# A change to a kernel

A Trainium2 kernel in Tile. Each change is traced through the code before it is run; then its result is given, and at the end why.

## The inputs

From the reference program:

~~~python
D_MODEL = 1024
BATCH = 1
SEQ = 1024
DEPTH = 1
CONV_DIM = D_MODEL
CONV_KERNEL = 31
SSM_EXPAND = 2
SSM_DIM = SSM_EXPAND * D_MODEL
SSM_HEAD_DIM = 64
SSM_HEADS = SSM_DIM // SSM_HEAD_DIM
SSM_GROUPS = 4
SSM_STATE = 128
SSM_CONV = 4
SSM_CHUNK = 128
SSM_BC = 2 * SSM_GROUPS * SSM_STATE
FFN_DIM = 2816
FFN_CONV = 3
DN_ALPHA = (2 * DEPTH) ** 0.25
DN_BETA = (8 * DEPTH) ** -0.25
LN_EPS = 1e-5
RMS_EPS = 1e-5
IN_SIZES = (2 * CONV_DIM, SSM_DIM, SSM_DIM + SSM_BC, SSM_HEADS, D_MODEL, D_MODEL)
IN_DIM = sum(IN_SIZES)
kernel_name = "hybrid_conformer_ssd_deepnorm"
_drawn_inputs = setup_inputs
def setup_inputs(seed: int = 0) -> dict:
    key = jax.random.key(seed)
    ks = jax.random.split(key, 32)
    f32 = jnp.float32
    nrm = lambda k, shape, s: (jax.random.normal(k, shape, f32) * s).astype(f32)
    gain = lambda k, shape: 1.0 + 0.05 * jax.random.normal(k, shape, f32)
    small = lambda k, shape: 0.02 * jax.random.normal(k, shape, f32)
    dt0 = jnp.exp(jax.random.uniform(ks[12], (DEPTH, SSM_HEADS), f32)
                  * (math.log(0.1) - math.log(0.001)) + math.log(0.001))
    return {
        "x": jax.random.normal(ks[0], (BATCH, SEQ, D_MODEL), f32),
        "ln_in_g": gain(ks[1], (D_MODEL,)),
        "ln_in_b": small(ks[2], (D_MODEL,)),
        "w_in": nrm(ks[3], (DEPTH, D_MODEL, IN_DIM), D_MODEL ** -0.5),
        "conv_dw_w": nrm(ks[4], (DEPTH, CONV_KERNEL, CONV_DIM), CONV_KERNEL ** -0.5),
        "conv_dw_b": small(ks[5], (DEPTH, CONV_DIM)),
        "conv_ln_g": gain(ks[6], (DEPTH, CONV_DIM)),
        "conv_ln_b": small(ks[7], (DEPTH, CONV_DIM)),
        "w_conv_out": nrm(ks[8], (DEPTH, CONV_DIM, D_MODEL), DN_BETA * CONV_DIM ** -0.5),
        "ssm_conv_w": nrm(ks[9], (DEPTH, SSM_CONV, SSM_DIM + SSM_BC), SSM_CONV ** -0.5),
        "ssm_conv_b": small(ks[10], (DEPTH, SSM_DIM + SSM_BC)),
        "ssm_dt_bias": dt0 + jnp.log(-jnp.expm1(-dt0)),
        "ssm_a_log": jnp.log(jax.random.uniform(ks[13], (DEPTH, SSM_HEADS), f32, 1.0, 16.0)),
        "ssm_d": gain(ks[14], (DEPTH, SSM_HEADS)),
        "ssm_norm_w": gain(ks[15], (DEPTH, SSM_DIM)),
        "w_ssm_out": nrm(ks[16], (DEPTH, SSM_DIM, D_MODEL), DN_BETA * SSM_DIM ** -0.5),
        "w_o": nrm(ks[17], (DEPTH, D_MODEL, D_MODEL), DN_BETA * D_MODEL ** -0.5),
        "ln1_g": gain(ks[18], (DEPTH, D_MODEL)),
        "ln1_b": small(ks[19], (DEPTH, D_MODEL)),
        "w_ffn_up": nrm(ks[20], (DEPTH, D_MODEL, 2 * FFN_DIM), DN_BETA * D_MODEL ** -0.5),
        "ffn_dw_w": nrm(ks[21], (DEPTH, FFN_CONV, 2 * FFN_DIM), FFN_CONV ** -0.5),
        "ffn_dw_b": small(ks[22], (DEPTH, 2 * FFN_DIM)),
        "w_ffn_down": nrm(ks[23], (DEPTH, FFN_DIM, D_MODEL), DN_BETA * FFN_DIM ** -0.5),
        "ln2_g": gain(ks[24], (DEPTH, D_MODEL)),
        "ln2_b": small(ks[25], (DEPTH, D_MODEL)),
    }
def setup_inputs(seed=0):
    import zlib
    import numpy as np
    out = dict(_drawn_inputs(seed))
    spreads = {}
    factors = {'ln_in_b': 2.68,
     'conv_dw_b': 8.0,
     'conv_ln_g': 8.0,
     'conv_ln_b': 43.425,
     'ssm_conv_b': 8.0,
     'ssm_d': 8.0,
     'ssm_norm_w': 6.706,
     'ln1_b': 2.833,
     'ffn_dw_b': 8.0,
     'ln2_b': 2.812}
    for name, (base, spread) in spreads.items():
        noise = np.random.default_rng([zlib.crc32(name.encode()), seed]).standard_normal(out[name].shape)
        drawn = base * np.exp(spread * noise) if base else spread * noise
        out[name] = __import__('jax').numpy.asarray(drawn.astype(out[name].dtype))
    for name, factor in factors.items():
        out[name] = (out[name] * factor).astype(out[name].dtype)
    return out
~~~

## The kernel

This version passes the check below. Parts that the changes do not touch are left out, as marked.

~~~python
from contextlib import ExitStack
import concourse.bass as bass
import concourse.tile as tile
from concourse import mybir
from concourse.masks import make_identity, make_lower_triangular, make_upper_triangular
from concourse._compat import with_exitstack
F32 = mybir.dt.float32
F32R = mybir.dt.float32r
AF = mybir.ActivationFunctionType
ALU = mybir.AluOpType
AX = mybir.AxisListType
PSUM = bass.MemoryType.PSUM
DRAM = bass.MemoryType.DRAM
P = 128
D = 1024
T = 1024
HALF = 512
KD = D // P
FF = 2816
NF = FF // P
KC = 31
HEADS = 32
GROUPS = 4
# ... lines 24 to 29 stand in the diff
PC_LG = PC_CB + 8
PC_LB = PC_LG + 8
PC_SW = PC_LB + 8
PC_SB = PC_SW + 24 * 4
PC_FW = PC_SB + 24
PC_FB = PC_FW + 44 * 3
PC_SD = PC_FB + 44
PC_NW = PC_SD + 16
PC_N = PC_NW + 16
RW_ING, RW_INB, RW_1G, RW_1B, RW_2G, RW_2B = (i * D for i in range(6))
RW_AL = 6 * D
RW_N = RW_AL + HEADS
CT_A, CT_G, CT_X, CT_B, CT_C, CT_GA, CT_GB, CT_Z = 0, 8, 16, 32, 36, 40, 48, 56
# ... lines 43 to 47 left out
def kernel_body(
    ctx: ExitStack,
    tc: tile.TileContext,
    x: bass.AP,
    wcol: bass.AP,
# ... lines 53 to 63 left out
):
    nc = tc.nc
    V, A, G, TE, SY = nc.vector, nc.scalar, nc.gpsimd, nc.tensor, nc.sync
    def pool(name, bufs=1, **kw):
        return tc.tile_pool(name=name, bufs=bufs, reuse_waits="tile", **kw)
    const = ctx.enter_context(tc.tile_pool(name="const", bufs=1))
    big = ctx.enter_context(tc.tile_pool(name="big", bufs=4))
    wst = ctx.enter_context(tc.tile_pool(name="wst", bufs=3))
    wsp = ctx.enter_context(tc.tile_pool(name="wsp", bufs=3))
    dram = ctx.enter_context(tc.tile_pool(name="scr", bufs=1, space=DRAM))
# ... lines 74 to 76 left out
    def bank(which):
        n_ps[0] += 1
        pl, tag = (pacc, "acc") if which else (psm, "sm")
        return pl.tile([P, 512], F32, tag=tag, name=f"{tag}{n_ps[0]}")
# ... lines 81 to 98 left out
    pc = const.tile([P, PC_N + 80], F32, name="pc")
    a_log = statep.tile([P, HEADS], F32, name="a_log")
    u_halo = statep.tile([P, 24, 3], F32, name="u_halo")
    G.memset(u_halo, 0.0)
# ... lines 103 to 106 left out
    h_scr = [dram.tile([HALF, D], F32, name=f"h_scr{i}") for i in range(2)]
    hT_scr = dram.tile([P, KD, HALF], F32, name="hT_scr")
    m_scr = [dram.tile([8, P, HALF], F32, name=f"m_scr{i}") for i in range(2)]
    h1_scr = dram.tile([T, D], F32, name="h1_scr")
    first_scr = [dram.tile([2, P, HALF], F32, name=f"first_scr{j}") for j in range(NF)]
    NK = NF // 2
    b11_scr = [dram.tile([P, HALF], F32, name=f"b11_scr{k}") for k in range(NK)]
    t1_scr = [dram.tile([P, HALF], F32, name=f"t1_scr{k}") for k in range(NK)]
    b2_scr, t32_scr = (
        [dram.tile([P, T], F32, name=f"{n}_scr{k}") for k in range(NK)] for n in ("b2", "t32")
    )
    acs_scr = [dram.tile([P, P], F32, name=f"acs_scr{i}") for i in range(2)]
    nrm_scr = [dram.tile([4, P], F32, name=f"nrm_scr{i}") for i in range(2 * GROUPS)]
    c_scr = [dram.tile([8, P, HALF], F32, name=f"c_scr{i}") for i in range(2)]
    g_scr = [dram.tile([8, P, HALF], F32, name=f"g_scr{i}") for i in range(2)]
    low_scr = {
        ct: dram.tile([P, D], F32, name=f"low_scr{ct}")
        for ct in range(CT_X, CT_N)
        if not CT_GB <= ct < CT_Z
# ... lines 126 to 133 stand in the diff
        with tc.high_priority(offset=4000):
            st = wst.tile([P, D], F32, tag="st", name=f"st_{name}")
            SY.dma_start(st, src)
            w = wsp.tile([P, 2, D], F32R, tag="w", name=f"w_{name}")
            casts.append(A.copy(w[:, 0, :], st))
            if kept is not None:
                SY.dma_start(w[:, 1, :].bitcast(F32), kept)
            else:
                los.append(
                    sub.tensor_tensor(
                        out=w[:, 1, :], in0=st, in1=w[:, 0, :].bitcast(F32), op=ALU.subtract
                    )
                )
            if keep is not None:
                SY.dma_start(keep, w[:, 1, :].bitcast(F32))
        return w
    def col_weights(hh, ct, sub=V):
        scr = low_scr.get(ct)
        return weights(
            wcol[ct], f"c{hh}_{ct}", None if hh else scr, scr if hh else None, sub
        )
    def issue_after(later, earlier):
        tc.add_manual_dep(
            later.ins,
            earlier.ins.name,
            mybir.DependencyInfo(mybir.DependencyClass.NoSync, mybir.DependencyReason.DATA),
            reason="issue order",
        )
    def big_tile(name):
        return Parts(big.tile([P, KD, HALF], F32R, tag="big", name=f"{name}_{i}") for i in "hl")
    def mm3(ps, wa, xa, start, stop, more=False):
        TE.matmul(ps, wa(0), xa(0), start=start, stop=False, skip_group_check=more)
        TE.matmul(ps, wa(0), xa(1), start=False, stop=False, skip_group_check=more)
        TE.matmul(ps, wa(1), xa(0), start=False, stop=stop, skip_group_check=more)
    def project(ps, w, xs):
        for k in range(KD):
            mm3(
                ps,
                lambda i: w[:, i, k * P : (k + 1) * P],
                lambda i: xs[:, i, k, :],
                k == 0,
                k == KD - 1,
            )
# ... lines 177 to 193 left out
    def row(pl, start, n, name, tag=None, eng=SY):
# ... lines 195 to 198 left out
        return V.bn_stats(out=st[:, q, :], in_=t[:, q * 512 : (q + 1) * 512])
    def ln_stats(pl, tiles, name, sts=None, keep=None):
# ... lines 201 to 206 left out
        for i, t in enumerate(tiles):
            if sts:
                st = sts[i]
            else:
                st = pl.tile([P, 2, 6], F32, tag="ln_st", bufs=2, name=f"st_{name}{i}")
                for q in range(2):
                    part = ln_part(pl, t, st, q)
# ... lines 214 to 221 left out
        V.reciprocal(out=rs, in_=rs)
# ... lines 223 to 232 left out
        with tc.high_priority(offset=6000):
# ... lines 234 to 237 left out
    in_order, parts_of, offs, aggrs, lows = [], [], [], [], []
# ... lines 239 to 246 left out
    def ln_in_first(pl, gb, fs):
        hT = big_tile("hT0")
        if True:
# ... lines 250 to 259 left out
            for pair in range(2):
                with tc.high_priority(offset=3500 if pair else 6000):
# ... lines 262 to 297 left out
                    for low in range(2):
                        for k in range(KD):
                            src = pts[k // 2][:, k % 2, :]
# ... lines 301 to 315 left out
                    for q in range(0, KD, 4):
                        lo = V.tensor_tensor(
# ... lines 318 to 323 left out
        return hT
    def second_input(pl):
        hT = big_tile("hT1")
        for k in range(0, KD, 2):
            f = pl.tile([P, 2, HALF], F32, tag="f", bufs=3, name=f"f1_{k}")
            SY.dma_start(f, hT_scr[:, k : k + 2, :])
            A.copy(hT[:, 0, k : k + 2, :], f)
            V.tensor_tensor(
                out=hT[:, 1, k : k + 2, :],
                in0=f,
                in1=hT[:, 0, k : k + 2, :].bitcast(F32),
                op=ALU.subtract,
            )
        return hT
    def residual_rows(pl, hh):
        gb = [pl.tile([P, D], F32, tag="f", bufs=3 - hh, name=f"in{hh}_{i}") for i in range(2)]
        for i in range(2):
            G.dma_start(gb[i], gin[i])
        for t in range(4):
            mv, rstd = in_norms[4 * hh + t]
            ts = slice(hh * HALF + t * P, hh * HALF + (t + 1) * P)
            xt = pl.tile([P, D], F32, tag="r", bufs=2 - hh, name=f"r{hh}_{t}")
            G.dma_start(xt, x[ts, :])
            for step in ln_apply(xt, mv, rstd, 0, *gb):
                issue_after(step, los[-1])
            G.dma_start(h_scr[hh][t * P : (t + 1) * P, :], xt)
    def time_steps(hh, ps, dtc, work, by_head):
        A.activation(out=dtc, in_=ps, func=AF.Identity, bias=pc[:, PC_DTB : PC_DTB + 1])
        pt = bank(0)
        for c in range(4):
            TE.matmul(
                pt[:, c * HEADS : (c + 1) * HEADS],
                dtc[:, c * P : (c + 1) * P],
                quads,
                start=True,
                stop=True,
# ... lines 360 to 362 left out
        v, s, s2, q, a = (work[:, i * n : (i + 1) * n] for i in range(5))
        ea = work[:, 5 * n : 6 * n + HEADS]
# ... lines 365 to 367 left out
        A.activation(out=e, in_=v, func=AF.Abs)
        A.activation(out=ea, in_=ea, func=AF.Exp, scale=-1.0)
        V.tensor_scalar_add(s, e, 2.0)
        V.reciprocal(out=s, in_=s)
# ... lines 372 to 380 left out
        V.scalar_tensor_tensor(out=q, in0=q, scalar=1.0, in1=s, op0=ALU.add, op1=ALU.mult)
        V.tensor_scalar_max(v, v, 0.0)
        V.scalar_tensor_tensor(out=dtv, in0=q, scalar=2.0, in1=v, op0=ALU.mult, op1=ALU.add)
# ... lines 384 to 408 left out
        A.activation(out=ev, in_=pe[:, : 2 * n], func=AF.Exp)
        V.tensor_mul(wds, dtv, edc[:, 0].rearrange("p c h -> p (c h)"))
    def column(hh, hT, ct):
        ps = bank(1)
        project(ps, col_weights(hh, ct), hT)
        return ps
    def dt_columns(hh, hT, behind=None):
        with tc.high_priority(offset=4000):
            st = wst.tile([P, D], F32, tag="st", name=f"st_dt{hh}")
            dt_w = st[:, : KD * HEADS].rearrange("p (k h) -> p k h", k=KD)
            SY.dma_start(dt_w, wdt)
        ps = bank(1)
# ... lines 421 to 435 left out
    def first_columns(hh, hT, cts):
        if hh:
            return [dt_columns(hh, hT)] + [column(hh, hT, ct) for ct in cts]
        ws = [col_weights(hh, ct, sub) for ct, sub in zip(cts, (G, G, V))]
        _, root, hi, lo, lo_2, root_2, root_3 = in_order[:7]
        issue_after(casts[0], root)
        for part in parts_of[4:8]:
            issue_after(part, hi)
        for aggr in aggrs[2:4]:
            issue_after(los[2], aggr)
        issue_after(lo, los[2])
        issue_after(root_2, lows[3])
        for low in lows[4:8]:
            issue_after(low, root_3)
        issue_after(lo_2, offs[0])
        pss = [bank(1) for _ in cts]
        for q in range(2):
            ts = slice(q * 256, (q + 1) * 256)
            for n, (i, j) in enumerate(((0, 0), (1, 0), (0, 1))):
                steps = [(k, o) for k in range(KD) for o in range(3)]
                for k, o in steps if n != 1 else sorted(steps, key=lambda s: s[1]):
                    mm = TE.matmul(
                        pss[o][:, ts],
                        ws[o][:, i, k * P : (k + 1) * P],
                        hT[:, j, k, ts],
                        start=n == 0 and k == 0,
                        stop=n == 2 and k == KD - 1,
                    )
        return [dt_columns(hh, hT, mm)] + pss
    def conv4(pl, hh, ps, j, o=None, kept=None):
        u = pl.tile([P, HALF + 3], F32, tag="u", bufs=3, name=f"u{hh}_{j}")
        if o is None:
            o = pl.tile([P, HALF], F32, tag="xbc", bufs=4, name=f"xbc{hh}_{j}")
        wc = PC_SW + j * 4
        if kept is None:
            A.copy(u[:, 3:], ps)
        else:
            SY.dma_start(u[:, 3:], kept)
            ps = u[:, 3:]
        A.copy(u[:, :3], u_halo[:, j, :])
        A.activation(out=o, in_=ps, func=AF.Identity, scale=pc[:, wc + 3 : wc + 4])
        for k in range(3):
            V.scalar_tensor_tensor(
                out=o,
                in0=u[:, k : k + HALF],
                scalar=pc[:, wc + k : wc + k + 1],
                in1=o,
                op0=ALU.mult,
                op1=ALU.add,
            )
        if hh == 0:
# ... lines 487 to 506 stand in the diff
                in1=c,
# ... lines 508 to 515 stand in the diff
            silu = A.activation(
                out=zs[:, i, :], in_=column(hh, hT, CT_Z + 4 * g + i), func=AF.Silu
            )
            if g and i:
                issue_after(silu, exps[-1])
        return zs
    held = []
    def ssd_group(pl, hh, g, xT, BT, CT, zs):
# ... lines 524 to 529 left out
        ssum = pl.tile([P, HALF], F32, tag="ssum", name=f"ssum{hh}_{g}")
        for c in range(4):
            nm = f"{hh}_{g}_{c}"
            cs = slice(c * P, (c + 1) * P)
            first = hh == 0 and c == 0
# ... lines 535 to 537 left out
            SY.dma_start(
# ... lines 539 to 549 left out
            for h in range(8):
                A.activation(
# ... lines 552 to 554 left out
                    scale=-1.0,
                    bias=acs[:, c, 8 * g + h : 8 * g + h + 1],
# ... lines 557 to 564 left out
            cbm = pl.tile([P, P], F32, tag="cbm", name=f"cbm{nm}")
# ... lines 566 to 579 left out
            for i in range(4):
                pair = [(2 * i + k, py[k * HP : (k + 1) * HP, i * P : (i + 1) * P]) for k in (0, 1)]
                for h, o in pair:
                    TE.matmul(o, xs[:, h * HP : (h + 1) * HP], m[:, h, :], start=True, stop=first)
                if not first:
# ... lines 585 to 588 left out
            if not last:
                pn = bank(0)
                TE.matmul(pn, bt, xsd, start=True, stop=True)
                if first:
# ... lines 593 to 598 left out
            for i in range(4):
                k = PC_SD + 4 * g + i
                skip = V.scalar_tensor_tensor(
                    out=xT[:, i, cs],
                    in0=xT[:, i, cs],
                    scalar=pc[:, k : k + 1],
                    in1=py[:, i * P : (i + 1) * P],
# ... lines 606 to 611 stand in the diff
            sq = pl.tile([P, 4, P], F32, tag="sq", name=f"sq{nm}")
            A.activation(out=sq, in_=xT[:, :, cs], func=AF.Square)
            V.tensor_add(sq[:, 0:2], sq[:, 0:2], sq[:, 2:4])
            V.tensor_add(ssum[:, cs], sq[:, 0], sq[:, 1])
        def scaled():
            rstd = pl.tile([P, HALF], F32, tag="rstd", name=f"rstd{hh}_{g}")
            rows = pl.tile([P, P], F32, tag="rows", name=f"rows{hh}_{g}")
            pv = bank(0)
# ... lines 620 to 628 left out
            A.activation(out=rows, in_=pv[:, :P], func=AF.Sqrt, bias=eps, scale=1.0 / HALF)
            V.reciprocal(out=rows, in_=rows)
            scr = nrm_scr[hh * GROUPS + g]
            G.dma_start(scr, rows.rearrange("(j r) l -> j r l", j=4)[:, 0, :])
            G.dma_start(rstd, scr.rearrange("j l -> (j l)").partition_broadcast(P))
            for i in range(4):
# ... lines 635 to 643 left out
                held.append(by_row)
        def parts(yT):
            ks = slice((g % 2) * 4, (g % 2) * 4 + 4)
            hi, lo = yT[:, 0, ks], yT[:, 1, ks]
            for n in (slice(0, 2), slice(2, 4)):
                A.copy(hi[:, n], xT[:, n])
# ... lines 650 to 653 left out
    def ssm_out_first(pl, hh, yT):
        for j in range(8):
            w = weights(wssm[j, 0], f"so{hh}_{j}")
            ps = bank(1)
            project(ps, w, yT)
            y = pl.tile([P, HALF], F32, tag="ya", bufs=2, name=f"ya{hh}_{j}")
            A.copy(y, ps)
            SY.dma_start(y_scr[hh][j], y)
    def gate_first(pl, hh, hT, js):
        for j in js:
            pg = bank(1)
            project(pg, col_weights(hh, CT_GA + j), hT)
            ga = pl.tile([P, HALF], F32, tag="ya", bufs=2, name=f"gt{hh}_{j}")
            A.activation(out=ga, in_=pg, func=AF.Sigmoid)
            SY.dma_start(g_scr[hh][j], ga)
    def keep_first(pl, qp, pre):
        fs = [qp.tile([P, HALF], F32, tag="first", bufs=3, name=f"pre{i}") for i in range(4)]
        for i, ps in enumerate(pre[1:]):
            A.copy(fs[i], ps)
            A.dma_start(pre_scr[i], fs[i])
        work = pl.tile([P, 4, 2 * P], F32, tag="t2", name="sp0")
        by_head = pl.tile([P, P], F32, name="sp_rows0")
        time_steps(0, pre[0], fs[3], work.rearrange("p k t -> p (k t)"), by_head)
    def mixers(hh, hT):
        pre = first_columns(hh, hT, (CT_B, CT_C, CT_X)) if hh else None
        with pool(f"mixers{hh}") as pl:
            if hh:
                time_steps(
                    hh,
                    pre[0],
                    *(
                        pl.tile([P, n], F32, tag=tag, bufs=bufs, name=f"{tag}_sp{hh}")
                        for n, tag, bufs in ((HALF, "rstd", 1), (8 * P, "m", 1), (P, "cbm", 1))
                    ),
                )
            scaled = parts = None
            def convolved(n, g, ct, j, o=None):
                if g or ct > CT_X and n == 2:
                    return conv4(pl, hh, column(hh, hT, ct), j, o)
                if hh:
                    return conv4(pl, hh, pre[1 + n], j, o)
                return conv4(pl, hh, None, j, o, pre_scr[n])
            for g in range(GROUPS):
                BT = convolved(0, g, CT_B + g, 16 + g)
                CT = convolved(1, g, CT_C + g, 20 + g)
                xT = pl.tile([P, 4, HALF], F32, tag="x4", bufs=2, name=f"x4_{hh}_{g}")
                for i in range(4):
                    convolved(2, g, CT_X + 4 * g + i, 4 * g + i, xT[:, i, :])
                zs = z_gate(pl, hh, hT, g)
                if g:
                    gate_first(pl, hh, hT, (g - 1,))
                    scaled()
                if g == 1:
                    yT = big_tile(f"yT{hh}_0")
                if g in (1, 2):
                    parts(yT)
                split_2 = parts
                scaled, parts = ssd_group(pl, hh, g, xT, BT, CT, zs)
                if g == 3:
                    ssm_out_first(pl, hh, yT)
                    yT = big_tile(f"yT{hh}_2")
                    split_2(yT)
# ... lines 716 to 739 stand in the diff
        stats = pl.tile([P, 2, HALF], F32, tag="stats", name=f"stats{hh}")
        mean, var = stats[:, 0, :], stats[:, 1, :]
        n = 8
        pairs = [pl.tile([P, 2, HALF], F32, tag=f"c{i}", name=f"cc{hh}_{i}") for i in range(n // 2)]
        cs = []
        for i in range(n):
            G.dma_start(pairs[i // 2][:, i % 2, :], c_scr[hh][i])
            cs.append(pairs[i // 2][:, i % 2, :])
        G.tensor_add(mean, cs[0], cs[1])
        for c in cs[2:]:
            G.tensor_add(mean, mean, c)
        pm = bank(0)
        TE.matmul(pm, mean_w, mean, start=True, stop=True)
        for i, c in enumerate(cs):
# ... lines 754 to 756 left out
            else:
                sq = squares[:, i % 2, :]
                A.activation(out=sq, in_=c, func=AF.Square)
                G.tensor_add(var, var, sq)
        pv = bank(0)
        TE.matmul(pv, mean_w, var, start=True, stop=True)
        A.activation(out=var, in_=pv, func=AF.Sqrt, bias=eps)
        V.reciprocal(out=var, in_=var)
        sT = place()
        for i, c in enumerate(cs):
            V.tensor_mul(c, c, var)
            A.activation(
# ... lines 769 to 771 left out
                scale=pc[:, PC_LG + i : PC_LG + i + 1],
                bias=pc[:, PC_LB + i : PC_LB + i + 1],
# ... lines 774 to 776 left out
    def mixed(pl, hh, sT, during):
        mixT = big_tile(f"mixT{hh}")
        for j in range(8):
            ga = pl.tile([P, HALF], F32, tag="yb", bufs=2, name=f"gl{hh}_{j}")
            SY.dma_start(ga, g_scr[hh][j])
            mb = pl.tile([P, HALF], F32, tag="mb", bufs=2, name=f"ml{hh}_{j}")
# ... lines 783 to 790 left out
    def out_proj(pl, rs, hh, mixT):
# ... lines 792 to 815 left out
        for t in range(4):
            mv, rstd = ln_stats(pl, rs[t : t + 1], f"o{hh}_{t}", sts[t : t + 1])
            ln_apply(rs[t], mv, rstd, 0, g, b)
    def out_proj_pairs(pl, rs, mixT, g, b, done, behind):
        for t in range(4):
            SY.dma_start(rs[t], h_scr[1][t * P : (t + 1) * P, :])
        for pair in range(2):
# ... lines 823 to 844 left out
            for t in ts:
                mv, rstd = ln_stats(pl, rs[t : t + 1], f"o1_{t}")
                ln_apply(rs[t], mv, rstd, 0, g, b)
                done(t)
    def product(ps, w, xs, first):
        for k in range(4):
            mm3(
                ps,
                lambda i: w(i)[:, k * P : (k + 1) * P],
                lambda i: xs(i)[:, k, :],
                first and k == 0,
                k == 3,
                not first,
            )
    def split_pair(pl, src, name, n=D, bufs=None, tag="w"):
        w = pl.tile([P, 2, n], F32R, tag=tag, bufs=bufs, name=f"w_{name}")
        A.copy(w[:, 0, :], src)
        V.tensor_tensor(out=w[:, 1, :], in0=src, in1=w[:, 0, :].bitcast(F32), op=ALU.subtract)
        return w
    def ffn_blocks(tp, qp, mixT):
        g, b = row(tp, RW_1G, D, "ln1_g"), row(tp, RW_1B, D, "ln1_b")
        rows = [tp.tile([P, D], F32, tag="row", bufs=3, name=f"r{t}") for t in range(4)]
        for t in range(4):
            SY.dma_start(rows[t], h1_scr[t * P : (t + 1) * P, :])
        def by_channels(r):
            pv = []
            for q in range(2):
                pt = bank(0)
# ... lines 873 to 875 left out
                pv.append(pt.rearrange("p (k t) -> p k t", k=4))
            return pv
        def parts(dst, src):
            A.copy(dst(0), src)
            V.tensor_tensor(out=dst(1), in0=src, in1=dst(0).bitcast(F32), op=ALU.subtract)
# ... lines 881 to 892 left out
        def block_sums(t):
# ... lines 894 to 897 left out
            t0, t1, t2 = (
# ... lines 899 to 918 left out
        return {
# ... lines 920 to 923 left out
            "t2": lambda i: sums[2][:, i],
# ... lines 925 to 927 left out
    def pair_first(bl, src, name, done):
        w = weights(src, name)
        ps = bank(1)
        for q, block in enumerate(("b11", "b21")):
            product(ps, lambda i: w[:, i, q * HALF : (q + 1) * HALF], bl[block], q == 0)
            done(q, ps)
    def pair_weights(pl, src1, src2, name, shared):
        with tc.high_priority(offset=2000):
            r1, r2 = (
                wst.tile([P, D], F32, tag="st", name=f"r{n}{name}")
                if shared
                else pl.tile([P, D], F32, tag="raw", bufs=2, name=f"r{n}{name}")
                for n in "ab"
            )
            SY.dma_start(r1, src1)
            SY.dma_start(r2, src2)
            a11, a12, a21, a22 = r1[:, :HALF], r1[:, HALF:], r2[:, :HALF], r2[:, HALF:]
            s3 = pl.tile([P, HALF], F32, tag="s3", name=f"s3_{name}")
            V.tensor_tensor(out=s3, in0=a11, in1=a21, op=ALU.add)
            V.tensor_tensor(out=a21, in0=a21, in1=a22, op=ALU.add)
            V.tensor_tensor(out=a11, in0=a21, in1=a11, op=ALU.add)
            V.tensor_tensor(out=a12, in0=a12, in1=a11, op=ALU.add)
            w24 = split_pair(wsp, r1, f"s24_{name}")
            w10 = split_pair(wsp, r2, f"s10_{name}")
            w3 = split_pair(pl, s3, f"s3_{name}", HALF, 2)
        return w24, w10, w3
    def pair_rest(bl, ws, s, seeded, second_late, second_early, first_late):
        w24, w10, w3 = ws
        ps, pz = bank(0), bank(0)
        if seeded:
            A.copy(ps, s)
        product(ps, lambda i: w24[:, i, :HALF], bl["t2"], not seeded)
        if not seeded:
            V.tensor_tensor(out=ps, in0=s, in1=ps, op=ALU.add)
        A.copy(s, ps)
        product(pz, lambda i: w3[:, i], bl["t3"], True)
        product(ps, lambda i: w10[:, i, :HALF], bl["t1"], False)
        A.copy(second_late, ps)
        V.tensor_tensor(out=second_late, in0=pz, in1=second_late, op=ALU.subtract)
        product(ps, lambda i: w24[:, i, HALF:], bl["b22"], False)
# ... lines 968 to 976 stand in the diff
        rows = []
        for t in range(4):
            xt = pl.tile([P, D], F32, tag="x", bufs=4, name=f"x1_{t}")
            G.dma_start(xt, x[HALF + t * P : HALF + (t + 1) * P, :])
            rows.append(xt)
        for pair in range(2):
            pts = [bank(0).rearrange("p (k t) -> p k t", k=2) for _ in range(4)]
# ... lines 984 to 999 left out
            for k in range(KD):
                A.activation(
                    out=f2[:, k, :],
                    in_=pts[k // 2][:, k % 2, :],
                    func=AF.Identity,
                    scale=gb[:, k : k + 1],
                    bias=gb[:, KD + k : KD + k + 1],
                )
            ts = slice(2 * pair * P, 2 * (pair + 1) * P)
            G.dma_start(hT_scr[:, :, ts], f2)
            b11, b21, b12, b22 = (f[:, ks] for f in (fs[pair], f2) for ks in (slice(0, 4), slice(4, 8)))
            t2 = pl.tile([P, 4, 2 * P], F32, tag="t2", name=f"t2_{pair}")
            def parts(dst, src):
                A.copy(dst(0), src)
                V.tensor_tensor(out=dst(1), in0=src, in1=dst(0).bitcast(F32), op=ALU.subtract)
            V.tensor_tensor(out=b11, in0=b11, in1=b12, op=ALU.subtract)
            V.scalar_tensor_tensor(
                out=t2, in0=b11, scalar=-1.0, in1=b22, op0=ALU.mult, op1=ALU.subtract
            )
            parts(lambda i: sums[2][:, i, :, ts], t2)
            V.tensor_tensor(out=b12, in0=b12, in1=b22, op=ALU.subtract)
            parts(lambda i: b2[:, i, 0:4, ts], b12)
            parts(lambda i: sums[1][:, i, :, ts], b11)
            V.tensor_tensor(out=b21, in0=b21, in1=t2, op=ALU.add)
            parts(lambda i: b2[:, i, 4:8, ts], b21)
            parts(lambda i: sums[0][:, i, :, ts], b22)
        return {
            "b11": lambda i: hT[:, i, 0:4, :],
            "b21": lambda i: hT[:, i, 4:8, :],
            "b22": lambda i: sums[0][:, i],
            "t1": lambda i: sums[1][:, i],
            "t2": lambda i: sums[2][:, i],
            "t3": lambda i: b2[:, i, 0:4, :],
            "t4": lambda i: b2[:, i, 4:8, :],
        }
    def in_first(qp, bl, j):
        def done(q, ps):
            f = qp.tile([P, HALF], F32, tag="first", bufs=3, name=f"in_first{q}_{j}")
            if not q:
                A.copy(f, ps)
# ... lines 1040 to 1087 stand in the diff
            A.copy(f, ps)
            A.dma_start(first_scr[j][q], f)
        pair_first(bl, wup[2 * j], f"ue{j}", done)
    stores = []
    def up_rest(upp, bl, j, before):
        ws = pair_weights(upp, wup[2 * j], wup[2 * j + 1], f"{j}", j % 2 or not j)
        ug, uv = (
            upp.tile([P, T + 32], F32, tag="u", bufs=3, name=f"f{n}{j}") for n in ("ug", "uv")
        )
        s = upp.tile([P, HALF], F32, tag="s", bufs=2, name=f"s{j}")
        SY.dma_start(s, first_scr[j][0])
        SY.dma_start(ug[:, 2 : 2 + HALF], first_scr[j][1])
        G.memset(ug[:, :2], 0.0)
        G.memset(uv[:, :2], 0.0)
        early, late = slice(2, 2 + HALF), slice(2 + HALF, 2 + T)
        pair_rest(
            bl,
            ws,
            s,
            j > 1,
            uv[:, late],
            uv[:, early],
# ... lines 1110 to 1113 left out
        for jj, u in ((j, ug), (NF + j, uv)):
            o = upp.tile([P, T], F32, tag="o", bufs=3, name=f"fo{jj}")
            wc = PC_FW + 3 * jj
# ... lines 1117 to 1130 left out
        A.activation(out=og, in_=og, func=AF.Silu, bias=pc[:, PC_FB + j : PC_FB + j + 1])
# ... lines 1132 to 1139 left out
        early, late = slice(0, HALF), slice(HALF, T)
# ... lines 1141 to 1145 left out
        V.tensor_tensor(out=t[:, early], in0=a[:, late], in1=b[:, late], op=ALU.subtract)
        V.tensor_tensor(out=a[:, late], in0=a[:, early], in1=a[:, late], op=ALU.subtract)
        V.tensor_tensor(out=t[:, late], in0=t[:, early], in1=a[:, early], op=ALU.subtract)
        G.dma_start(t32_scr[j - NK], t)
        G.dma_start(t1_scr[j - NK], a[:, late])
    def down(upp, dp):
# ... lines 1152 to 1166 left out
        c4.append(upp.tile([P, HALF], F32, tag="s3", name="c4_last"))
# ... lines 1168 to 1191 left out
        def load(p, k):
# ... lines 1193 to 1203 left out
            with tc.high_priority(offset=4000):
                st = raw("dr")
# ... lines 1206 to 1291 left out
        for p, (banks, first, then) in enumerate(products):
# ... lines 1293 to 1303 left out
            ws = {k: kept.get(k) or load(p, k) for k in range(end, NK)}
# ... lines 1305 to 1308 left out
    def ln_out(dp, t, r, g, b, st=None):
        halves = [slice(q * HALF, (q + 1) * HALF) for q in range(2)]
        with tc.high_priority(offset=200 if t == 7 else 0):
            if st is not None:
                mv, rstd = ln_stats(dp, [r], f"f{t}", [st])
                mean, op, rstd = mv[:, 0, 0:1], ALU.subtract, rstd[:, 0:1]
            else:
                sums = dp.tile([P, 3], F32, tag="ln_sums", bufs=2, name=f"sums_f{t}")
                mean, op, square, rstd = sums[:, 0:1], ALU.add, sums[:, 1:2], sums[:, 2:3]
                out_of = dp.tile([P, T + 32], F32, tag="u", bufs=3, name=f"sq_f{t}")
                A.activation(
                    out=out_of[:, :D], in_=r, func=AF.Identity, scale=-1.0 / D, accum_out=mean
                )
                A.activation(out=out_of[:, :D], in_=r, func=AF.Square, bias=mean, accum_out=square)
                A.activation(out=rstd, in_=square, func=AF.Sqrt, bias=eps, scale=1.0 / D)
                V.reciprocal(out=rstd, in_=rstd)
            for cs in halves:
# ... lines 1326 to 1328 left out
                V.scalar_tensor_tensor(
                    out=r[:, cs], in0=r[:, cs], scalar=rstd, in1=b[:, cs], op0=ALU.mult, op1=ALU.add
                )
                SY.dma_start(out[t * P : (t + 1) * P, cs], r[:, cs])
    warm(46)
    with pool("lnin0", side="right") as pl:
        gb = pl.tile([P, 2 * KD], F32, name="gb_col")
        fs = []
        hT = ln_in_first(pl, gb, fs)
        in_stack = ExitStack()
# ... lines 1339 to 1361 stand in the diff
        def during_first(j):
            if j == 0:
# ... lines 1364 to 1371 stand in the diff
            if j == 0:
                normed.append(
                    conv_norm(
                        pl,
                        0,
                        lambda: pl.tile([P, 2, KD, HALF], F32R, tag="sT", name="sT0"),
                    )
                )
            elif j == 3:
                residual_rows(pl, 1)
# ... lines 1382 to 1388 stand in the diff
        out_proj(pl, rs, 0, mixT)
        for t in range(4):
# ... lines 1391 to 1396 stand in the diff
    with pool("trans") as tp:
        bl = ffn_blocks(tp, qp, mixT)
    n_first = 0
    def firsts_to(n):
        nonlocal n_first
        while n_first < min(n, NF):
            up_first(qp, bl, n_first)
# ... lines 1404 to 1406 left out
    upp = ctx.enter_context(pool("up"))
    before = None
    for j in range(NF):
        firsts_to(LEAD + (j + 1) * (NF - LEAD) // (NF - 1))
        before = up_rest(upp, bl, j, before)
    ffn_stack.close()
    dp = ctx.enter_context(pool("down", side="right"))
    down(upp, dp)
_OUT = "out_0_dram"
def _pack(inputs):
# ... lines 1417 to 1425 left out
    part = [w_in[:, o[i] : o[i + 1]] for i in range(9)]
    ca, cg, cz, cx, cb, cc, cdt, cga, cgb = part
    wcol = np.concatenate([flat(cols(w)) for w in (ca, cg, cx, cb, cc, cga, cgb, cz)])
# ... lines 1429 to 1482 left out
def kernel(**inputs):
# ... lines 1484 to 1487 left out
    args = [
        nc.dram_tensor(k, v.shape, mybir.dt.from_np(v.dtype), kind="ExternalInput").ap()
        for k, v in arrays.items()
    ]
    args.append(nc.dram_tensor(_OUT, (T, D), F32, kind="ExternalOutput").ap())
# ... lines 1493 to 1496 left out
~~~

## The check

Each version is built for the chip and then run in the instruction-level simulator with its race detector on. The run must end, and the outputs must be finite and agree with the reference within bounds. A version can fail by a data race, a semaphore race, a deadlock, NaN or inf, wrong values, a read of memory that it has not written, or a refusal by the build. The simulator fills memory that was never written with NaN and refuses most reads of bytes that still belong to an earlier tile. Tile gives a tile its slot at its first write; tiles of one tag take their slots in the order in which the code first writes them, while other ready work may be reordered; a deadlock over slots is found when the kernel is built. The race detector takes semaphore waits and drains, with what follows from them, as order. Queue order serves between TensorE's matmuls and transposes, except in the row-tile case below; on another engine it does not order a compute instruction's write after an earlier compute instruction's read, whatever the distance. It also counts as data races, when nothing orders them, two engines on one PSUM bank and 32-partition quadrant, reads included; two matmuls from different row tiles of one tiling mode into one bank and quadrant; and two Pool instructions in which different Q7 cores both read or both write the same 16 partitions, the cores being counted from each operand's start partition. A wait on an engine's compute instruction covers its earlier compute instructions. Most reads of SBUF or PSUM bytes last written under another tensor's name are refused, padding included.

## Change 1, to the kernel above

~~~diff
--- before.py
+++ after.py
@@ -24,6 +24,7 @@
 HP = 64
 ALPHA = 2.0 ** 0.25
 EPS = 1e-5
+PACE = 100
 PC_DTB = 0
 PC_CW = 1
 PC_CB = PC_CW + 8 * KC
@@ -126,8 +127,7 @@
     }
     pre_scr = [dram.tile([P, HALF], F32, name=f"pre_scr{i}") for i in range(3)]
     v_scr = [dram.tile([P, T + KC - 1], F32, name=f"v_scr{i}") for i in range(8)]
-    gb_scr = [dram.tile([8, P, HALF], F32, name=f"gb_scr{i}") for i in range(2)]
-    in_first_scr = [dram.tile([2, P, HALF], F32, name=f"in_first_scr{j}") for j in range(12)]
+    in_first_scr = [dram.tile([2, P, HALF], F32, name=f"in_first_scr{j}") for j in range(8)]
     y_scr = [dram.tile([8, P, HALF], F32, name=f"y_scr{i}") for i in range(2)]
     casts, los, exps = [], [], []
     def weights(src, name, keep=None, kept=None, sub=V):
@@ -487,20 +487,28 @@
             A.copy(u_halo[:, j, :], u[:, HALF : HALF + 3])
         A.activation(out=o, in_=o, func=AF.Silu, bias=pc[:, PC_SB + j : PC_SB + j + 1])
         return o
-    def conv31(j):
-        v = convp.tile([P, T + KC - 1], F32, tag="v", bufs=2, name=f"v{j}")
-        SY.dma_start(v, v_scr[j])
-        wc = PC_CW + j * KC
-        c = convp.tile([P, T], F32, tag="c", bufs=2, name=f"c{j}")
-        A.activation(
-            out=c,
-            in_=v[:, KC - 1 :],
-            func=AF.Identity,
-            scale=pc[:, wc + KC - 1 : wc + KC],
-            bias=pc[:, PC_CB + j : PC_CB + j + 1],
-        )
-        for k in range(KC - 1):
-            V.scalar_tensor_tensor(
+    jobs = []
+    def conv_jobs(j):
+        held_tiles = []
+        def start():
+            v = convp.tile([P, T + KC - 1], F32, tag="v", bufs=2, name=f"v{j}")
+            SY.dma_start(v, v_scr[j])
+            wc = PC_CW + j * KC
+            c = convp.tile([P, T], F32, tag="c", name=f"c{j}")
+            A.activation(
+                out=c,
+                in_=v[:, KC - 1 :],
+                func=AF.Identity,
+                scale=pc[:, wc + KC - 1 : wc + KC],
+                bias=pc[:, PC_CB + j : PC_CB + j + 1],
+            )
+            held_tiles.extend((v, c))
+        def tap(k):
+            if not held_tiles:
+                start()
+            v, c = held_tiles
+            wc = PC_CW + j * KC
+            step = V.scalar_tensor_tensor(
                 out=c,
                 in0=v[:, k : k + T],
                 scalar=pc[:, wc + k : wc + k + 1],
@@ -508,8 +516,16 @@
                 op0=ALU.mult,
                 op1=ALU.add,
             )
-        for hh in range(2):
-            SY.dma_start(c_scr[hh][j], c[:, hh * HALF : (hh + 1) * HALF])
+            if k == KC - 2:
+                for hh in range(2):
+                    SY.dma_start(c_scr[hh][j], c[:, hh * HALF : (hh + 1) * HALF])
+            return step
+        jobs.extend((tap, k) for k in range(KC - 1))
+    def fill(n, behind):
+        with tc.high_priority(offset=-PACE):
+            for tap, k in jobs[:n]:
+                issue_after(tap(k), behind)
+        del jobs[:n]
     def z_gate(pl, hh, hT, g):
         zs = pl.tile([P, 4, HALF], F32, tag="zs", bufs=2, name=f"zs{hh}_{g}")
         for i in range(4):
@@ -606,6 +622,7 @@
                     op0=ALU.mult,
                     op1=ALU.add,
                 )
+            fill(6 if hh else 4, skip)
             while held and c == 0:
                 issue_after(held.pop(), skip)
             V.tensor_mul(xT[:, :, cs], xT[:, :, cs], zs[:, :, cs])
@@ -716,24 +733,39 @@
                     gate_first(pl, hh, hT, (3, 4))
                     scaled()
                     parts(yT)
-                with tc.high_priority(offset=-1500):
-                    conv31(4 * hh + g)
             gate_first(pl, hh, hT, range(5, 8))
         return yT
-    def gated(pl, hh, yT, during):
+    def gated(pl, hh, hT, yT, during):
+        gbs, sigmoids = [], []
+        def gate():
+            j = len(gbs)
+            pg = bank(1)
+            project(pg, weights(wcol[CT_GB + j], f"gb{hh}_{j}"), hT)
+            gb = pl.tile([P, HALF], F32, tag="gate", bufs=5 if hh else 8, name=f"gb{hh}_{j}")
+            sigmoids.append((len(casts), A.activation(out=gb, in_=pg, func=AF.Sigmoid)))
+            gbs.append(gb)
+        def in_front():
+            for n, sigmoid in sigmoids:
+                if len(casts) > n + 4:
+                    issue_after(casts[n + 4], sigmoid)
+            sigmoids[:] = [(n, i) for n, i in sigmoids if len(casts) <= n + 4]
+        gate()
         while held:
             issue_after(held.pop(), los[-1])
+        for _ in range(7):
+            gate()
+            in_front()
         for j in range(8):
-            gb = pl.tile([P, HALF], F32, tag="gate", bufs=2, name=f"gb{hh}_{j}")
-            SY.dma_start(gb, gb_scr[hh][j])
             ya = pl.tile([P, HALF], F32, tag="yb", bufs=2, name=f"yb{hh}_{j}")
             SY.dma_start(ya, y_scr[hh][j])
             ps = bank(1)
             project(ps, weights(wssm[j, 1], f"sp{hh}_{j}"), yT)
+            in_front()
             mb = pl.tile([P, HALF], F32, tag="mb", bufs=2, name=f"mb{hh}_{j}")
             V.tensor_add(mb, ya, ps)
-            V.tensor_mul(mb, mb, gb)
+            V.tensor_mul(mb, mb, gbs[j])
             SY.dma_start(m_scr[hh][j], mb)
+            fill(3, los[-1])
             during(j)
     def conv_norm(pl, hh, place):
         squares = pl.tile([P, 2, HALF], F32, tag="sq", name=f"csq{hh}")
@@ -968,9 +1000,7 @@
         first_late(ps)
         product(pz, lambda i: w10[:, i, HALF:], bl["t4"], False)
         V.tensor_tensor(out=second_early, in0=pz, in1=s, op=ALU.subtract)
-    IN_ROWS = [(CT_G + i, CT_A + i) for i in range(8)] + [
-        (CT_GB + 2 * i, CT_GB + 2 * i + 1) for i in range(4)
-    ]
+    IN_ROWS = [(CT_G + i, CT_A + i) for i in range(8)]
     def in_blocks(pl, qp, hT, fs, gb):
         sums = [qp.tile([P, 2, 4, HALF], F32R, name=f"h0s{i}") for i in (1, 2, 3)]
         b2 = big_tile("h0b2")
@@ -1040,48 +1070,34 @@
                 A.dma_start(in_first_scr[j][0], f)
             else:
                 A.activation(out=f, in_=ps, func=AF.Sigmoid)
-                A.dma_start(in_first_scr[j][1] if j < 8 else gb_scr[0][2 * j - 16], f)
+                A.dma_start(in_first_scr[j][1], f)
         pair_first(bl, wcol[IN_ROWS[j][0]], f"ie{j}", done)
     def in_rest(pl, bl, j):
         ws = pair_weights(pl, *(wcol[ct] for ct in IN_ROWS[j]), f"i{j}", j % 2 or not j)
         s = pl.tile([P, HALF], F32, tag="s", bufs=2, name=f"is{j}")
         SY.dma_start(s, in_first_scr[j][0])
         def half(n):
-            return pl.tile([P, HALF], F32, tag="o", bufs=4, name=f"io{n}_{j}")
-        if j < 8:
-            early_gate, late_gate = half("e"), half("l")
-            SY.dma_start(early_gate, in_first_scr[j][1])
-            v = pl.tile([P, T + KC - 1], F32, tag="v", name=f"vt{j}")
-            early, late = (v[:, KC - 1 + q * HALF : KC - 1 + (q + 1) * HALF] for q in range(2))
-            G.memset(v[:, : KC - 1], 0.0)
-            pair_rest(
-                bl,
-                ws,
-                s,
-                j > 1,
-                late,
-                early,
-                lambda ps: A.activation(out=late_gate, in_=ps, func=AF.Sigmoid),
-            )
-            V.tensor_mul(early, early, early_gate)
-            V.tensor_mul(late, late, late_gate)
-            G.dma_start(v_scr[j], v)
-        else:
-            n = 2 * j - 16
-            late, early, first = half("c"), half("b"), half("a")
-            pair_rest(
-                bl,
-                ws,
-                s,
-                True,
-                late,
-                early,
-                lambda ps: A.activation(out=first, in_=ps, func=AF.Sigmoid),
-            )
-            for hh, t in enumerate((early, late)):
-                A.activation(out=t, in_=t, func=AF.Sigmoid)
-                G.dma_start(gb_scr[hh][n + 1], t)
-            G.dma_start(gb_scr[1][n], first)
+            return pl.tile([P, HALF], F32, tag="o", bufs=3, name=f"io{n}_{j}")
+        early_gate, late_gate = half("e"), half("l")
+        SY.dma_start(early_gate, in_first_scr[j][1])
+        v = pl.tile([P, T + KC - 1], F32, tag="v", name=f"vt{j}")
+        early, late = (v[:, KC - 1 + q * HALF : KC - 1 + (q + 1) * HALF] for q in range(2))
+        G.memset(v[:, : KC - 1], 0.0)
+        pair_rest(
+            bl,
+            ws,
+            s,
+            j > 1,
+            late,
+            early,
+            lambda ps: A.activation(out=late_gate, in_=ps, func=AF.Sigmoid),
+        )
+        V.tensor_mul(early, early, early_gate)
+        done = V.tensor_mul(late, late, late_gate)
+        G.dma_start(v_scr[j], v)
+        conv_jobs(j)
+        if j > 2:
+            fill(7, done)
     def up_first(qp, bl, j):
         def done(q, ps):
             f = qp.tile([P, HALF], F32, tag="first", bufs=4, name=f"first{q}_{j}")
@@ -1339,23 +1355,23 @@
         qp = in_stack.enter_context(pool("inq"))
         keep_first(pl, qp, first_columns(0, hT, (CT_B, CT_C, CT_X)))
         bl = in_blocks(pl, qp, hT, fs, gb)
+    mix_stack, conv_stack = ExitStack(), ExitStack()
+    convp = conv_stack.enter_context(pool("conv", side="right"))
     n_first = 0
     def in_firsts_to(n):
         nonlocal n_first
         while n_first < min(n, len(IN_ROWS)):
             in_first(qp, bl, n_first)
             n_first += 1
-    IN_LEAD = 10
+    IN_LEAD = 8
     in_firsts_to(IN_LEAD)
     with pool("in") as pl:
         for j in range(len(IN_ROWS)):
-            in_firsts_to(IN_LEAD + (j + 1) * (len(IN_ROWS) - IN_LEAD) // (len(IN_ROWS) - 1))
+            in_firsts_to(len(IN_ROWS))
             in_rest(pl, bl, j)
     in_stack.close()
-    mix_stack = ExitStack()
     states_p = mix_stack.enter_context(pool("carried", side="right"))
     states.extend(states_p.tile([P, HALF], F32, name=f"state{g}") for g in range(GROUPS))
-    convp = mix_stack.enter_context(pool("conv", side="right"))
     yT = mixers(0, hT)
     normed = []
     with pool("comb0") as pl:
@@ -1364,8 +1380,9 @@
                 normed.append(second_input(pl))
             elif j == 3:
                 residual_rows(pl, 0)
-        gated(pl, 0, yT, during_first)
-    yT = mixers(1, normed.pop())
+        gated(pl, 0, hT, yT, during_first)
+    hT = normed.pop()
+    yT = mixers(1, hT)
     mix_stack.close()
     with pool("comb1") as pl:
         def during_second(j):
@@ -1382,7 +1399,8 @@
         def norm_of_second(j):
             if j == 0:
                 normed.append(conv_norm(pl, 1, lambda: big_tile("sT1")))
-        gated(pl, 1, yT, during_second)
+        gated(pl, 1, hT, yT, during_second)
+        assert not jobs
         mixT = mixed(pl, 0, normed.pop(), norm_of_second)
     with pool("rows0") as pl:
         rs = [pl.tile([P, D], F32, name=f"r0_{t}") for t in range(4)]
@@ -1391,6 +1409,7 @@
             SY.dma_start(h1_scr[t * P : (t + 1) * P, :], rs[t])
         with pool("mix1") as mp:
             mixT = mixed(mp, 1, normed.pop(), lambda j: None)
+    conv_stack.close()
     state_stack.close()
     ffn_stack = ExitStack()
     qp = ffn_stack.enter_context(pool("ffq", side="right"))
~~~

### Trace

1. The hunks, in the diff's order.
 - `PACE = 100` is a priority offset.
 - `gb_scr` is removed, and `in_first_scr` shrinks from 12 to 8 tiles.
 - `conv31` becomes `conv_jobs`, with one `tap` per step and `fill(n, behind)`. Tag "v" has bufs=2 and tag "c" now has one buffer. The stores to `c_scr[hh][j]` move into tap 29.
 - `ssd_group` calls `fill(6 if hh else 4, skip)` once per chunk.
 - `mixers` loses `conv31(4 * hh + g)`.
 - `gated` takes `hT`, computes eight gates into tag "gate" (bufs 8 or 5), uses `gbs[j]`, and calls `fill(3, los[-1])` before `during(j)`.
 - `IN_ROWS` has 8 entries. `in_first` and `in_rest` lose their gate branch, and tag "o" goes to bufs 3.
 - `in_rest` calls `conv_jobs(j)`, then `fill(7, done)` for j > 2.
 - The pool "conv" opens before the "in" phase and closes after "rows0"; `IN_LEAD` is 8.
 - `hT` is passed on to both `gated` calls, and `assert not jobs` follows the second.

2. `in_first_scr`: are all indices in range? `IN_ROWS` has indices 0 to 7, and `IN_LEAD = 8` runs `in_first` for all of them. `in_rest(0)` reads `in_first_scr[0][0]` and `[1]`; both were stored by `done(0)` and `done(1)`. Index 7 is the last of 8 tiles. The name `gb_scr` has no remaining reader in the printed lines, since `gated` now reads `gbs[j]`. Closed.

3. Tag "o" in `in_rest`: each trip makes two halves, `early_gate` and `late_gate`, and three slots serve two live tiles. The third slot takes the next early gate, and the muls of the trip before release the others. Closed.

4. The life of `hT` in tag "big", four slots, two per `big_tile`. In half 0, hT0 holds two, and b2, yT0_0 and yT0_2 use the other two in turn. `gated(0)` traces all eight gate projections before the loop, so hT0's last readers precede `second_input`, which is called from `during(0)` and writes hT1. hT1 waits only for gate matmuls. In half 1, hT1 is read by the gates, yT1_2 by the loop, and mixT0 and sT1 come after `gated`. `hT = normed.pop()` hands over hT1. No cycle appears.

5. Tag "gate" with bufs=5 in half 1: does gate 5 deadlock, being traced before any reader of gate 0? Its sigmoid waits for `V.tensor_mul(mb, mb, gbs[0])`, which needs projection 0 of `yT`. Gates 5, 6 and 7 can hold three "acc" banks, and projection 0 needs a fourth. `first_columns` for half 1 returns four "acc" tiles before the code reads any of them, so four banks are likely. The issue edges put `casts[n + 4]` behind sigmoid n. For gate 5 the casts after it are gate 6 (n), gate 7 (n+1), sp0 (n+2), sp1 (n+3) and sp2 (n+4). Sigmoid 5 needs mul 0, hence the sp0 cast, which lies before sp2. Gate 6 bars sp3 and needs mul 1; gate 7 bars sp4 and needs mul 2. Each barred cast lies behind what the sigmoid needs. No cycle.

6. The conv taps: are `v`, `c` and the edges sound? `start()` runs at the first tap of each j and loads `v_scr[j]`. `in_rest` traces `G.dma_start(v_scr[j], v)` before `conv_jobs(j)`, so the rows are written. The taps of j run in order, and c{j+1} takes the sole slot only after the two stores from c{j}, which are traced at tap 29. The `skip`, `done` and `los[-1]` instructions precede the taps in the code, so the edges point backwards. With `sub=V` the last `los` entry is a VectorE instruction. Operands are fp32 in SBUF from partition 0. Closed.

7. Number of taps against number of fills. There are 8 x 30 = 240 jobs.
 - `in_rest`, j = 3 to 7: 5 x 7 = 35. At j = 3 there are 120 jobs queued, so no fill runs short.
 - `mixers(0)`: 4 groups x 4 chunks x 4 = 64, total 99.
 - `gated(0)`: 8 x 3 = 24, total 123.
 - `mixers(1)`: 16 x 6 = 96, total 219.
 - `gated(1)`: 24, total 243.
 So `jobs` is empty at `assert not jobs`, and the build passes that line.

8. Who reads `c_scr`, and when? `c_scr[hh][j]` is stored at job number 30(j+1): j = 0 at 30, j = 6 at 210, j = 7 at 240. Inside `gated(1)` each trip runs `fill(3, los[-1])` and then `during(j)`. The count reaches 222 after trip 0, 225 after trip 1 and 240 after trip 6. `during_second` has `if j == 0:` with `conv_norm(pl, 0, ...)`. The hunk at old lines 1364 to 1371 ends with `def during_second(j):`, and the printed `if j == 0` follows directly, so this call does belong to trip 0.

9. `conv_norm` for half 0 runs `for i in range(n): G.dma_start(pairs[i // 2][:, i % 2, :], c_scr[hh][i])` with n = 8. At trip 0 only 222 taps are traced. Channels 0 to 6 are stored (210 ≤ 222), but channel 7 has had 12 of its 30 taps. Its stores into `c_scr[0][7]` are traced at trip 6, after this load. Could Tile's dependency order put the load behind them? Dependencies follow the order of the code: the load is a read with no earlier writer of slice 7, and the later store becomes a write after a read, held behind the load. The load therefore cannot see it on any schedule.

10. Is slice 7 written by anything else? `c_scr` is `dram.tile([8, P, HALF])`, one tile per half, with a store only at the last tap of each j. Slices 0 to 6 are written, so the tile has its place, but slice 7 is memory never written. In the earlier version all eight `conv31` calls were traced inside `mixers`, before either `gated(1)` or `conv_norm`. The removed call took that order with it.

11. The second norm, `conv_norm(pl, 1, ...)`, runs from `norm_of_second(0)` inside `mixed`, after the assert, so all 240 taps are traced and `c_scr[1][7]` is written. Only half 0 is affected.

12. Pools: "conv" opens on the right before "carried" and closes after it, so the right side nests. A space total cannot be formed, because many tiles are left out.

13. Weighing. The gate slots, the `hT` lifetime and the bank count all close. The load of `c_scr[0][7]`, 18 taps ahead of its store, is certain on every schedule and comes first. Were it taken as data it would be NaN, but the read of unwritten memory is met before any arithmetic on it. The forecast is a failure by reading never-written memory.

Verdict before the run: it reads memory that it has not written, or goes out of bounds (chance of passing: 4 in 100).

### Result

The version produced NaN or inf.

~~~text
NonfiniteError: c_scr0_189 has 65536 nan elements, 100%
~~~

## Trying a fix

Steps 8 to 10 found it. `c_scr0_189` is likely half 0's `c_scr`; its 65536 NaN elements are one 128 x 512 slice, channel 7, loaded after 222 of 240 taps. The norm must be traced after tap 240; trip 7 follows the last fill.

~~~diff
--- before.py
+++ after.py
@@ -1387,5 +1387,5 @@
     with pool("comb1") as pl:
         def during_second(j):
-            if j == 0:
+            if j == 7:
                 normed.append(
                     conv_norm(
~~~

At trip 7 all 240 taps and both stores of channel 7 are traced, so the load of `c_scr[0][7]` waits for its store. `normed` still holds the result before `mixed` pops it. `residual_rows(pl, 1)` at trip 3 now precedes the norm, but the printed tags of the two are separate, and no pool grows. The remaining risk is a second fault that the NaN hid, in left-out lines or in the gate slots. Chance of passing: 87 in 100.

The patched version passed the check.

The pass confirms that the first-half norm had run ahead of channel 7's store; it was not run on a chip. Moving the call from trip 0 to trip 7 is a cure: all the stores now precede the load in code order. The norm is now traced after the work of trips 0 to 6 of the second `gated`. Trip 6 would also follow tap 240. The other place to mend is the portions: portions of 8 in `in_rest` and 7 in the second `mixers` add up to 240 before the second `gated`, so all 240 taps are traced ahead of `during(0)`. The run tested neither.

## Why change 1 failed

The deciding rule is Tile's: it draws dependencies from the accesses in code order, so a read is ordered only after writes issued before it. A store traced later can only wait behind that read. The check supplies the NaN in unwritten memory. Before the change, every `conv31` call, with its stores, was traced inside `mixers`, ahead of the norm.

A chip would be harmed too (not run): the DMA would fetch whatever that DRAM held, and it would enter the mean and variance, taken over the channels, of every time step in the first half.

The trace in hindsight. The access at fault was found before the run. Step 13 expected a failure by reading never-written memory, while the checker reported that same read as nonfinite data.

Steps 7 to 9 decided it, and their counts hold. Step 7 rightly saw that `assert not jobs` passes; the assert comes after the load and does not guard it. Step 10 named the order lost with `conv31`. What missed was step 13's choice of the kind of failure, and with it the verdict: it set NaN aside, and NaN is what was reported.

The patched version keeps the gate slots of step 5 and the handing on of `hT` in step 4, and it passes with them. That agrees with both steps without proving every argument in them. Step 12 left the space total open; the build of the patched version found room for its pools.

To carry over. When a block of work is cut into jobs issued in portions, add up the portions issued before the first reader of each result, not only before the final assert that the list is empty.
